# A change to a kernel

A Trainium2 kernel in raw Bass. Each change is traced through the code before it is run; then its result is given, and at the end why.

## The inputs

From the reference program:

~~~python
D_MODEL = 1024
BATCH = 1
SEQ = 128
DEPTH = 1
DEC_BATCH = 1
DEC_SEQ = 512
PAST_LEN = 128
F32 = jnp.float32
GRID_W = 64
EPS = 1e-6
FNET_W = 256
FNET_GROUPS = 4
LRU_W = 256
LRU_BLOCKS = 4
LRU_CONV = 4
LRU_C = 8.0
SC_W = 256
SC_CONV = 3
MLA_HEADS = 8
Q_LORA = 384
KV_LORA = 256
NOPE = 64
ROPE = 32
V_DIM = 64
QK_DIM = NOPE + ROPE
MLA_OUT = MLA_HEADS * V_DIM
N_FREQ = ROPE // 4
ROPE_BASE = 10000.0
ATTN_SCALE = QK_DIM ** -0.5
Q_BLOCK = 128
N_BRANCH = 4
IN_WIDTHS = (FNET_W, LRU_W, LRU_W, SC_W, SC_W, SC_W, Q_LORA, KV_LORA, ROPE)
D_IN = FNET_W + 2 * LRU_W + 3 * SC_W + Q_LORA + KV_LORA + ROPE
N_GROUPS = 4
EXP_PER_GROUP = 8
N_EXPERTS = N_GROUPS * EXP_PER_GROUP
TOP_K = 2
D_EXPERT = 256
kernel_name = 'hybrid_diffusion_prefix_trunk_step'
~~~

The reference program's inputs, by name, type and shape:

~~~text
x_prompt: float32 [1, 128, 1024]
x_sample: float32 [1, 512, 1024]
cache_ckv: float32 [1, 1, 128, 256]
cache_krope: float32 [1, 1, 128, 32]
state_rglru: float32 [1, 1, 2, 256]
c: float32 [1, 1024]
c_ctx: float32 [1024]
norm1_g: float32 [1, 1024]
norm2_g: float32 [1, 1024]
w_ada: float32 [1, 1024, 6144]
b_ada: float32 [1, 6144]
w_in: float32 [1, 1024, 2208]
lru_conv: float32 [1, 4, 256]
lru_wa: float32 [1, 2, 4, 64, 64]
lru_ba: float32 [1, 2, 256]
lru_wx: float32 [1, 2, 4, 64, 64]
lru_bx: float32 [1, 2, 256]
lru_lam: float32 [1, 2, 256]
sc_conv: float32 [1, 3, 256]
g_qa: float32 [1, 384]
w_qb: float32 [1, 384, 8, 96]
g_kva: float32 [1, 256]
w_kvb: float32 [1, 256, 8, 128]
g_qn: float32 [1, 96]
g_kn: float32 [1, 96]
w_pf: float32 [1, 256, 1024]
w_pl: float32 [1, 256, 1024]
w_ps: float32 [1, 256, 1024]
w_pm: float32 [1, 512, 1024]
w_gate: float32 [1, 1024, 4096]
w_out: float32 [1, 1024, 1024]
w_gr: float32 [1, 1024, 4]
b_gr: float32 [1, 4]
w_er: float32 [1, 1024, 32]
b_er: float32 [1, 32]
w1: float32 [1, 32, 1024, 256]
w3: float32 [1, 32, 1024, 256]
w2: float32 [1, 32, 256, 1024]
~~~

## The kernel

This version passes the check below. Parts that the changes do not touch are left out, as marked.

~~~python
from contextlib import ExitStack
import numpy as np
import concourse.bass as bass
from concourse import mybir
P = 128
D = 1024
KD = D // P
NLAT = 512
NCTX = 128
NT = NLAT + NCTX
TT = NT // P
LT = NLAT // P
# ... lines 13 to 15 left out
H = 8
NOPE, ROPE, VD = 64, 32, 64
QK = NOPE + ROPE
# ... lines 19 to 25 left out
ADA = 6 * D // P
ADA_CHUNKS = 12
NG, NE8, NE = 4, 8, 32
FE = 256
C = 80
NX = (2 * NT - 1) // C
CHUNKS = NE + NX
# ... lines 33 to 43 left out
EW = KD * 2 * FE + 2 * D
W13 = KD * 2 * FE
# ... lines 46 to 62 left out
TINY, NTINY = columns([("ss1", TT), ("ss2", TT), ("ssq", 2 * TT), ("sskr", KT), ("rs", 16), ("mhalf", 10),
                       ("sp4", 4), ("nsp4", 4), ("lm", 4), ("lr", 4), ("ls", 4), ("lp", 4), ("lq", 4), ("hb", 8),
                       ("fin", 4), ("gcol", 1), ("mx", 2), ("nmx", 2), ("rsum", 2), ("rinv", 2), ("wt", 2 * TT),
                       ("pause", 4)])
Z_NAMES = ["xl0", "xl1", "c0", "c1", "xs0", "xs1", "gl0", "gl1", "b0", "b1", "uf0", "uf1"]
FRONT = [("ada_a", 1)] + [(f"xt{k}", 1) for k in range(KD)]
# ... lines 69 to 76 stand in the diff
JOB = {n: i for i, (n, _) in enumerate(FRONT)}
def filled_count(name):
    return sum(not n.startswith("ada") for n, _ in FRONT[:JOB[name] + 1])
def drained_count(n):
# ... lines 81 to 91 stand in the diff
    with ctx:
        def sb(name, n, dt=F32):
            return ctx.enter_context(nc.sbuf_tensor(name, [P, n], dt))
        def sem(name):
            return ctx.enter_context(nc.semaphore(name))
        def view(t, at, *shape):
            v = t[:, at:at + int(np.prod(shape))]
            if len(shape) == 1:
                return v
            names = "abcd"[:len(shape)]
# ... lines 102 to 107 stand in the diff
        xg = view(r_w, TT * D, 2, D)
        wide = view(r_w, (TT + 2) * D, D)
        yab = view(r_w, 0, 2, 2, D)
# ... lines 111 to 120 left out
        y_sb = view(r_b, 0, 2, D)
        xgT = view(r_b, 2 * D, 2, KD, C)
# ... lines 123 to 131 left out
        o_tok = view(r_c, 4 * NT, TT, H * VD)
        wexp = [r_a[:, 0:EW], r_c[:, 0:EW]]
        r_t = sb("r_t", 2 * H * QK)
# ... lines 135 to 141 stand in the diff
        qkv_tok = view(r_v, 0, TT, QKV)
        v_sb = view(r_v, 0, KT, H * VD)
        kr_tok = view(sb("r_kr", KT * ROPE), 0, KT, ROPE)
# ... lines 145 to 172 left out
        scond = view(sb("scond", 2 * KD), 0, KD, 2)
        ada = view(sb("ada", ADA * 2), 0, ADA, 2)
        mod1 = view(sb("mod1", KD * 2), 0, KD, 2)
        rowsrc = view(sb("rowsrc", 8 * KD), 0, 8, KD)
        rowsT = sb("rowsT", P)
# ... lines 178 to 183 left out
        chunk_tok = ints[:, tok0:tok0 + CHUNKS]
# ... lines 185 to 200 left out
        def col(name, i=0, n=1):
            return cols[:, COLS[name][0] + i:COLS[name][0] + i + n]
# ... lines 203 to 206 left out
        def tiny(name, i=0, n=None):
            lo, hi = TINY[name]
            return tinys[:, lo + i:(lo + i + n) if n else hi]
        def spread(ap, axis, n):
            v = ap.unsqueeze(axis)
            shape = list(v.shape)
            shape[axis] = n
            return v.broadcast_to(shape)
        ident, tri = const("ident"), const("tri")
# ... lines 216 to 225 left out
        ada_used = sem("ada_used")
        filled = sem("front_filled")
# ... lines 228 to 236 left out
        s_mod1 = sem("mod1_ready")
# ... lines 238 to 252 left out
        s_kss = sem("head_squares")
        s_krs = sem("head_sums")
# ... lines 255 to 260 stand in the diff
        s_nmx = sem("max_ready")
        s_prob = sem("probs_ready")
        s_T = sem("probT_filled")
        s_pT = sem("probT_ready")
        s_V = sem("pv_filled")
        s_o = sem("o_ready")
# ... lines 267 to 294 left out
        w13_loaded = [sem(f"w13_loaded{i}") for i in range(2)]
        w2_loaded = [sem(f"w2_loaded{i}") for i in range(2)]
        xg_loaded = [sem(f"xg_loaded{i}") for i in range(2)]
        s_xT = sem("xgT_filled")
        s_xTd = sem("xgT_ready")
        s_A = sem("hidden_filled")
        s_eth = sem("expert_tanh")
        s_e1 = sem("expert_gated")
        s_hT = sem("hidden_ready")
        s_Y = sem("y_filled")
        s_ya = sem("y_half_act")
        s_yd = sem("y_half_dve")
        y_stored = [sem(f"y_stored{i}") for i in range(2)]
# ... lines 308 to 311 left out
        x_T, x_Td, x_A, x_th, x_g, x_h = (sem("x_filledT"), sem("x_readyT"), sem("x_hidden"), sem("x_tanh"),
# ... lines 313 to 317 left out
            def step(ins):
                n[0] += 1
                ins.then_inc(s, 1)
                eng.wait_ge(s, n[0])
            return step
        def take(eng, name):
            eng.wait_ge(filled, filled_count(name))
            return psum[:, JOB[name] % 4, :]
        def drain(name):
            return drained[JOB[name] % 4]
        def wait_drained(eng, *names):
            for name in names:
                eng.wait_ge(drain(name), drained_count(JOB[name]))
        def ring_wait(eng, name):
            n = USE[name]
            eng.wait_ge(ring_loaded[n % 2], 16 * (n // 2 + 1))
            return wring[n % 2]
        block = ctx.enter_context(nc.Block())
        @block.sync
        def _(sp):
            def load(name, dst, src):
                sp.dma_start(dst, src).then_inc(loaded[name], 16)
            def ring_free(name):
# ... lines 341 to 344 left out
                if before.startswith("ada"):
                    sp.wait_ge(ada_used, int(before[3:]) + 1)
                else:
                    last = {"win0": "c1", "win1": "gl1", "win2": "uf1", "dft": "fy1", "qkvA": "qkv4",
                            "qkvB": "qkv4", "wkv": "vk5", "wq": "q4"}[before]
                    sp.wait_ge(filled, filled_count(last))
            def ring(name, src):
                ring_free(name)
                n = USE[name]
                sp.dma_start(wring[n % 2][:, 0:src.shape[1]], src).then_inc(ring_loaded[n % 2], 16)
            x_dram = a["x"].rearrange("(t p) d -> p t d", p=P)
            for s in (y_stored[0], y_stored[1], x_st):
                sp.sem_inc(s, 16)
# ... lines 358 to 368 left out
            ring("ada2", a["w_ada"][2])
            ring("ada3", a["w_ada"][3])
            for i in range(3):
                ring(f"win{i}", a["w_in"][i])
# ... lines 373 to 382 stand in the diff
                sp.dma_start(wb[:, s], a["w_br"][bass.ds(m + s, 1), :, :]
                             .rearrange("a p (k n) -> (a p) k n", k=10)).then_inc(wb_loaded[s], 16)
            sp.wait_ge(s_yl, 2)
            for s in range(2):
                ring_free(f"gate{s}")
# ... lines 388 to 390 left out
            wait_drained(sp, "ct4")
            sp.dma_start(out["krope"], kr_tok[:, LT, :]).then_inc(s_out, 16)
            sp.dma_start(out["ckv"].rearrange("p (k t) -> p k t", k=2), ckvT[:, :, NLAT:NT]).then_inc(s_out, 16)
            sp.wait_ge(s_rowsT, 1)
            sp.dma_start(rows_d.rearrange("i (k p) -> (i k) p", p=P), rowsT[0:8 * KD, :]).then_inc(s_rowsd, 16)
            sp.wait_ge(s_oTd, 4)
            for s in range(2):
                sp.dma_start(wexp[s][:, 0:W13], a["w_e"][s, :, 0:W13]).then_inc(w13_loaded[s], 16)
                sp.dma_start(wexp[s][:, W13:EW], a["w_e"][s, :, W13:EW]).then_inc(w2_loaded[s], 16)
# ... lines 400 to 416 left out
            sp.dma_start(chunk_tok[0:C, 0:2], table_d.rearrange("(c p) a -> p (c a)", p=C)[:, 0:2],
                         allow_slow_non_contiguous=True) \
                .then_inc(s_tab[0], 16)
            sp.dma_start(chunk_tok[0:C, 2:CHUNKS], table_d.rearrange("(c p) a -> p (c a)", p=C)[:, 2:CHUNKS],
                         allow_slow_non_contiguous=True) \
                .then_inc(s_tab[1], 16)
            def store_y(c, s):
                sp.wait_ge(s_ya, c + (s + 3))
# ... lines 425 to 438 stand in the diff
            n_x = sp.value_load(xinfo[0:1, NX:NX + 1], min_val=0, max_val=NX)
            with sp.Fori(0, NX) as x:
                with sp.If(x < n_x):
                    sp.wait_ge(x_st, (x + 1) * 16)
                    sp.wait_ge(s_yzero, 16)
                    e = sp.value_load(xinfo[0:1, bass.ds(x, 1)], min_val=0, max_val=NE - 1)
                    sp.dma_start(wexp[0], a["w_e"][bass.ds(e, 1), :, :].rearrange("a p n -> (a p) n")) \
                        .then_inc(x_w, 16)
                    sp.dma_start(xtok_id[0:C, :], table_d.rearrange("(c p) a -> c p a", p=C)
                                 [bass.ds(x + NE, 1), :, :].rearrange("a p b -> (a p) b")).then_inc(x_idx, 16)
                    sp.wait_ge(x_yd, x + 1)
                    sp.dma_start(y_d.rearrange("(c p) d -> c p d", p=C)[bass.ds(x + NE, 1), :, :]
                                 .rearrange("a p d -> (a p) d"), y_sb[0:C, 0, :]).then_inc(x_st, 16)
# ... lines 452 to 456 left out
        def _(pe):
            mm, flip = nc.tensor.matmul, nc.tensor.transpose
            def begin(name):
                n = JOB[name]
                if n >= 4:
                    pe.wait_ge(drained[n % 4], drained_count(n - 4))
                return psum[:, n % 4, :]
# ... lines 464 to 481 stand in the diff
                o = begin(f"xt{k}")
                for t in range(TT):
                    ins = flip(o[:, t * P:(t + 1) * P], xtok[:, t, k * P:(k + 1) * P], ident)
                ins.then_inc(filled, 1)
            def wide_z(name):
                i = Z_NAMES.index(name)
                w = ring_wait(pe, f"win{i // 4}").rearrange("p (j k n) -> p j k n", j=4, k=KD)
                o = begin(name)
                for k in range(KD):
                    ins = both(o, w[:, i % 4, k, :], h1T[:, k, :], start=(k == 0), stop=(k == KD - 1))
                ins.then_inc(filled, 1)
            def lru_gates(d, j):
                for x in range(2):
# ... lines 495 to 497 left out
                    both(o, lruw[:, (d * 2 + x) * 2 + j, :], xc[:, j, :], start=True, stop=True).then_inc(filled, 1)
# ... lines 499 to 510 left out
            for t in range(TT):
# ... lines 512 to 515 left out
                ins.then_inc(filled, 1)
            wait_drained(pe, *[f"fa{t}" for t in range(TT)])
            w = ring_wait(pe, "dft").rearrange("p (t s n) -> p t s n", t=LT, s=2)
            wc = const("dftc").rearrange("p (s n) -> p s n", s=2)
            for j in range(2):
# ... lines 521 to 528 left out
                ins.then_inc(filled, 1)
            def qkv(t):
                o = begin(f"qkv{t}")
                for k in range(KD):
                    w = ring_wait(pe, "qkvA" if k < 4 else "qkvB")[:, (k % 4) * QKV:(k % 4 + 1) * QKV]
# ... lines 534 to 536 left out
                ins.then_inc(filled, 1)
            def latents_T(t):
                o = begin(f"ct{t}")
                pe.wait_ge(s_qn, t + 1)
                for i in range(CT):
                    ins = flip(o[:, i * P:(i + 1) * P], qkv_tok[:, t, i * P:(i + 1) * P], ident)
                ins.then_inc(filled, 1)
            qkv(0)
            for t in range(1, TT):
# ... lines 546 to 556 stand in the diff
                    wait_drained(pe, *[f"ct{u}" for u in range(TT)])
                    pe.wait_ge(loaded["ckv"], 16)
                w = ring_wait(pe, "wkv")[:, 0:2 * D].rearrange("p (k n) -> p k n", k=2)
                for k in range(2):
                    for n in range(2):
                        ins = mm(o[:, n * 512:(n + 1) * 512], ckvT[:, k, t * P:(t + 1) * P],
                                 w[:, k, n * 512:(n + 1) * 512], start=(k == 0), stop=(k == 1))
                ins.then_inc(filled, 1)
            def queries(t):
                o = begin(f"q{t}")
                w = ring_wait(pe, "wq")[:, 0:3 * H * QK].rearrange("p (k n) -> p k n", k=3)
# ... lines 568 to 571 left out
                ins.then_inc(filled, 1)
            def heads_T(name, n):
# ... lines 574 to 577 left out
                ins.then_inc(filled, 1)
# ... lines 579 to 603 left out
            for i, (h, t) in enumerate(UNITS):
                keys = [0, 1, 2, 3, 5] if t < LT else [4]
                pe.wait_ge(s_prob, i + 1)
                if i >= 1:
                    pe.wait_ge(s_pT, i)
                for j in range(len(keys)):
                    ins = flip(psum[:, 2, j * P:(j + 1) * P], prob[:, i % 2, j * P:(j + 1) * P], ident)
# ... lines 611 to 619 stand in the diff
                ins.then_inc(s_V, 1)
            pe.wait_ge(s_o, len(UNITS))
            for p in range(4):
                for t in range(TT):
                    ins = flip(psum[:, p, t * P:(t + 1) * P], o_tok[:, t, p * P:(p + 1) * P], ident)
# ... lines 625 to 644 left out
            wo = [ring_wait(pe, "woutA"), ring_wait(pe, "woutB")]
# ... lines 646 to 672 left out
            for t in range(TT + 1):
                for u in range(min(t + 1, TT)):
                    ins = mm(psum[:, 1, t * NE:(t + 1) * NE], tri if u == t else ones[:, :], msum[:, u, :],
                             start=(u == 0), stop=(u == min(t, TT - 1)))
            ins.then_inc(s_pre, 1)
            def hidden(w, s):
# ... lines 679 to 685 stand in the diff
                w2 = w[:, W13:EW].rearrange("p (k n) -> p k n", k=2)
                for k in range(2):
                    for n in range(2):
                        ins = mm(y[0:C, n * 512:(n + 1) * 512], hT[:, s, k, :], w2[:, k, n * 512:(n + 1) * 512],
                                 start=(k == 0), stop=(k == 1))
                return ins
            def chunk_T(s):
# ... lines 693 to 716 stand in the diff
                    pe.wait_ge(x_in, (x + 1) * 16)
                    chunk_T(0).then_inc(x_T, 1)
                    pe.wait_ge(x_Td, x + 1)
                    pe.wait_ge(x_w, (x + 1) * 16)
                    hidden(wexp[0], 0).then_inc(x_A, 1)
                    pe.wait_ge(x_h, x + 1)
                    project(wexp[0], 0, psum[:, 2, :]).then_inc(x_Y, 1)
        @block.scalar
        def _(act):
            step = stepper(act, act_step)
            A = nc.scalar.activation
            act.wait_ge(loaded["cond"], 16)
            A(scond, cond, ACT.Tanh, scale=0.5).then_inc(s_aact, 1)
            act.wait_ge(s_lam, 1)
            A(tiny("lr"), tiny("lm"), ACT.Exp, scale=-1.0).then_inc(s_aact, 1)
            act.wait_ge(loaded["x"], 16)
            for t in range(TT):
                if t:
                    act.wait_ge(s_sq1, t)
                A(sqx, xtok[:, t, :], ACT.Square, scale=D ** -0.5, accum_out=tiny("ss1", t, 1)).then_inc(s_sq1, 1)
            act.wait_ge(s_mod1, 1)
            for k in range(0, KD, 2):
                o = take(act, f"xt{k}")
                A(h1T[:, k, 0:NLAT], o[:, 0:NLAT], ACT.Identity, bias=ada[:, k, 0:1], scale=mod1[:, k, 0:1])
                A(h1T[:, k, NLAT:NT], o[:, NLAT:NT], ACT.Identity, bias=ada[:, k, 1:2],
                  scale=mod1[:, k, 1:2]).then_inc(drain(f"xt{k}"), 1)
            def copy_z(n):
                o = take(act, n)
                kind, j = n[:-1], int(n[-1])
                if kind == "xl":
                    A(xl_pad[:, j, XLAT:XLAT + NLAT], o[:, 0:NLAT], ACT.Copy)
                    A(xl_pad[:, j, XCTX:XCTX + NCTX], o[:, NLAT:NT], ACT.Copy).then_inc(drain(n), 1)
# ... lines 749 to 751 left out
                A({"gl": gl, "c": c_sb, "b": b_sb, "uf": uf}[kind][:, j, :], o[:, 0:NT], ACT.Copy) \
                    .then_inc(drain(n), 1)
            def lru_act(n):
# ... lines 755 to 758 left out
                A(lt[:, 0, :], o[:, 0:NT], ACT.Tanh, bias=tiny("hb", n, 1), scale=0.5) \
                    .then_inc(drain(f"l{d}{j}r"), 1)
                o = take(act, f"l{d}{j}i")
                A(lt[:, 1, :], o[:, 0:NT], ACT.Tanh, bias=tiny("hb", 4 + n, 1), scale=0.5) \
                    .then_inc(drain(f"l{d}{j}i"), 1)
# ... lines 764 to 766 left out
                A(lt[:, 3, :], lt[:, 2, :], ACT.Square).then_inc(s_lact, 1)
            def lru_root(n):
                act.wait_ge(s_ldve, 3 * n + 1)
                A(lt[:, 3, :], lt[:, 3, :], ACT.Sqrt, scale=0.25).then_inc(s_lact, 1)
# ... lines 771 to 777 left out
            for j in range(2):
                act.wait_ge(s_gpoly, j + 1)
                A(yf[:, j, :], yf[:, j, :], ACT.Tanh, scale=GELU_C).then_inc(s_gtanh, 1)
# ... lines 781 to 796 left out
            def keys_act(t):
# ... lines 798 to 800 left out
                A(sqbuf[:, 0:H * NOPE], o[:, 0:H * NOPE], ACT.Square).then_inc(s_kss, 1)
                A(v_sb[:, t, :], o[:, 512:1024], ACT.Copy).then_inc(drain(f"vk{t}"), 1)
            def keys_T(t):
                o = take(act, f"kt{t}")
                A(kT[0:QK, :, t * P:(t + 1) * P], o[0:QK, :].rearrange("p (h n) -> p h n", h=H), ACT.Copy) \
                    .then_inc(drain(f"kt{t}"), 1)
            def queries_act(t):
                o = take(act, f"q{t}")
                act.wait_ge(s_krs, KT + t)
                A(sqbuf[:, :], o[:, 0:H * QK], ACT.Square).then_inc(s_kss, 1)
            wait_drained(act, "ct4")
# ... lines 812 to 829 left out
            for i in range(len(UNITS)):
                if i % 2:
# ... lines 832 to 835 left out
                    A(probT[:, 1, 0:w], psum[:, 2, 0:w], ACT.Copy).then_inc(s_pT, 1)
                if i + 2 < len(UNITS):
                    exps(i + 2)
            for p in (0, 2):
                act.wait_ge(s_oT, p + 1)
                A(oT[:, p, :], psum[:, p, 0:NT], ACT.Copy).then_inc(s_oTd, 1)
            act.sem_inc(s_gth, 2)
            with act.Fori(0, KD - 1, 2) as m:
                for g in range(8):
                    act.wait_ge(s_G, m * 4 + (g + 1))
                    act.wait_ge(s_mrg, m * 4 + (g + 1))
                    A(gth[:, g % 2, :], psum[:, (2 * g) % 4, 0:NT], ACT.Tanh, scale=0.5).then_inc(s_gth, 1)
# ... lines 848 to 853 left out
            for t in range(TT):
                act.wait_ge(s_ht, t + 1)
                A(h2T[:, :, t * P:(t + 1) * P], psum[:, 2 + t % 2, :].rearrange("p (k n) -> p k n", k=KD), ACT.Copy) \
                    .then_inc(s_htd, 1)
            act.wait_ge(s_rexp, 1)
            A(r("e4"), r("e4"), ACT.Exp).then_inc(s_ract, 1)
            act.wait_ge(s_rexp, 2)
            A(r("ed"), r("ed"), ACT.Exp).then_inc(s_ract, 1)
            act.wait_ge(s_slot, 2)
            act.sem_inc(s_ya, 2)
# ... lines 864 to 883 stand in the diff
            with act.Fori(0, NX) as x:
                with act.If(x < n_x):
# ... lines 886 to 892 stand in the diff
        def _(dve):
            v = nc.vector
# ... lines 895 to 902 left out
            v.tensor_scalar(scond, scond, 0.5, None, ALU.mult).then_inc(s_scond, 1)
# ... lines 904 to 925 left out
            v.tensor_scalar(tiny("hb"), col("ba", 0, 8), 0.5, None, ALU.mult).then_inc(s_sp, 1)
            dve.wait_ge(s_set, 4)
            v.tensor_tensor(tiny("gcol")[0:NOPE, :], col("gq")[0:NOPE, :], col("gk")[0:NOPE, :], ALU.mult)
# ... lines 929 to 941 stand in the diff
            for k in range(1, KD, 2):
                o = take(dve, f"xt{k}")
                v.tensor_scalar(h1T[:, k, 0:NLAT], o[:, 0:NLAT], mod1[:, k, 0:1], ada[:, k, 0:1], ALU.mult, ALU.add)
                v.tensor_scalar(h1T[:, k, NLAT:NT], o[:, NLAT:NT], mod1[:, k, 1:2], ada[:, k, 1:2],
                                ALU.mult, ALU.add).then_inc(drain(f"xt{k}"), 1)
            def conv(src, width, taps, w, dst, lat, cx, done):
# ... lines 948 to 956 left out
                v.scalar_tensor_tensor(out=dst[:, NLAT:NT], in0=src[:, at + k:at + k + NCTX], scalar=w(k),
                                       in1=convt[:, at:at + NCTX], op0=ALU.mult, op1=ALU.add).then_inc(done, 1)
# ... lines 959 to 962 left out
            for j in range(2):
# ... lines 964 to 966 left out
                v.tensor_tensor(cs_pad[:, j, SCTX:SCTX + NCTX], o[:, NLAT:NT], c_sb[:, j, NLAT:NT], ALU.mult) \
                    .then_inc(drain(f"xs{j}"), 1)
# ... lines 969 to 976 left out
            def lru_dve(n):
# ... lines 978 to 986 left out
                if d == 0:
# ... lines 988 to 993 left out
                    dve.sem_inc(s_ldve, 1)
                else:
# ... lines 996 to 1004 left out
                    dve.sem_inc(s_ldve, 1)
# ... lines 1006 to 1017 left out
            for t in range(TT):
                o = take(dve, f"fa{t}")
                v.tensor_copy(af[:, t, :], o[:, 0:512]).then_inc(drain(f"fa{t}"), 1)
            for j in range(2):
                o = take(dve, f"fy{j}")
                v.tensor_copy(yf[:, j, :], o[:, 0:NT]).then_inc(drain(f"fy{j}"), 1)
            def latents(t):
                o = take(dve, f"qkv{t}")
                dve.wait_ge(s_ssq, t + 1)
                v.tensor_copy(qkv_tok[:, t, :], o[:, 0:QKV]).then_inc(drain(f"qkv{t}"), 1)
# ... lines 1028 to 1033 left out
            def take_latents(t):
                o = take(dve, f"ct{t}")[:, 0:CT * P].rearrange("p (i n) -> p i n", i=CT)
                v.tensor_tensor(qcT[:, :, t * P:(t + 1) * P], o[:, 0:3, :], spread(col("g_qa", 0, 3), 2, P), ALU.mult)
                v.tensor_tensor(ckvT[:, :, t * P:(t + 1) * P], o[:, 3:CT, :], spread(col("g_kva", 0, 2), 2, P),
                                ALU.mult).then_inc(drain(f"ct{t}"), 1)
# ... lines 1039 to 1042 left out
            take_latents(TT - 1)
            dve.wait_ge(s_ksq, 1)
            step(v.tensor_reduce(tiny("sskr"), rot.rearrange("p a n -> p (a n)")[:, 0:KT * ROPE]
# ... lines 1046 to 1063 stand in the diff
                    dve.wait_ge(filled, filled_count(f"kt{t - 2}"))
                dve.wait_ge(s_kss, t + 1)
                v.tensor_copy(tokbuf[:, b, :, 0:NOPE], o[:, 0:512].rearrange("p (h n) -> p h n", h=H)) \
                    .then_inc(drain(f"vk{t}"), 1)
# ... lines 1068 to 1077 left out
            def queries_dve(t):
                n = KT + t
                o, b = take(dve, f"q{t}"), n % 2
                dve.wait_ge(filled, filled_count(f"kt{n - 2}" if n - 2 < KT else f"qt{n - 2 - KT}"))
                dve.wait_ge(s_kss, n + 1)
                v.tensor_copy(tokbuf[:, b, :, :], o[:, 0:H * QK].rearrange("p (h n) -> p h n", h=H)) \
                    .then_inc(drain(f"q{t}"), 1)
# ... lines 1085 to 1090 left out
            def take_queries(t):
                o = take(dve, f"qt{t}")
                v.tensor_scalar(qT[0:QK, :, t * P:(t + 1) * P], o[0:QK, :].rearrange("p (h n) -> p h n", h=H),
                                tiny("gcol")[0:QK, :], None, ALU.mult).then_inc(drain(f"qt{t}"), 1)
# ... lines 1095 to 1109 left out
            for i, (h, t) in enumerate(UNITS):
                if i % 2 == 0:
# ... lines 1112 to 1115 left out
                    v.tensor_copy(probT[:, 0, 0:w], psum[:, 2, 0:w]).then_inc(s_pT, 1)
                if i + 2 < len(UNITS):
                    maxima(i + 2)
# ... lines 1119 to 1126 stand in the diff
            dve.sem_inc(s_mrg, 2)
            with dve.Fori(0, KD - 1, 2) as m:
                for g in range(8):
                    s, b = divmod(g, 4)
                    dve.wait_ge(s_gth, m * 4 + (g + 3))
                    dve.wait_ge(s_R, m * 4 + (g + 1))
                    v.scalar_tensor_tensor(out=acc if b == 0 else gtmp, in0=gth[:, g % 2, :], scalar=1.0,
                                           in1=psum[:, (2 * g + 1) % 4, 0:NT], op0=ALU.add, op1=ALU.mult) \
# ... lines 1135 to 1176 left out
                step(v.tensor_reduce(r("mm"), eq, AX.X, ALU.max))
                step(v.tensor_tensor(hot, eq, spread(r("mm"), 2, n), ALU.is_equal))
            step(v.tensor_reduce(r("gmax"), lg[:, :, 0:NG], AX.X, ALU.max))
            v.tensor_tensor(r3("e4", NG), lg[:, :, 0:NG], spread(r("gmax"), 2, NG), ALU.subtract).then_inc(s_rexp, 1)
# ... lines 1181 to 1184 left out
            for g in range(NG):
                v.tensor_tensor(r3("mul", NE)[:, :, g * NE8:(g + 1) * NE8], lg[:, :, NG + g * NE8:NG + (g + 1) * NE8],
                                spread(r3("og", NG)[:, :, g], 2, NE8), ALU.mult).then_inc(s_part, 1)
# ... lines 1188 to 1233 left out
            step(v.tensor_tensor(r3("cmp", NE), spread(r("incl"), 1, NX),
                                 spread(const("xio"), 2, NE), ALU.is_le))
            step(v.tensor_reduce(r("xe"), r3("cmp", NE), AX.X, ALU.add))
            step(v.tensor_scalar(r("xe"), r("xe"), float(NE - 1), None, ALU.min))
            step(v.tensor_copy(xinfo[:, 0:NX], r("xe")))
# ... lines 1239 to 1256 stand in the diff
                    gate(x_th, x + 1, x_g, x + 1, 0, x_h)
            dve.wait_ge(loaded["g2r"], 16)
# ... lines 1259 to 1267 left out
        def _(pool):
            g = nc.gpsimd
            step = stepper(pool, pool_step)
            def rstd(x, n, done, add_eps=True):
                if add_eps:
                    step(g.tensor_scalar(x, x, EPS, None, ALU.add))
                g.tensor_tensor(x, x, tiny("mhalf", 0, n), ALU.pow).then_inc(done, 1)
# ... lines 1275 to 1283 left out
            pool.wait_ge(s_mod1, 1)
# ... lines 1285 to 1340 left out
            def gather(dst, idx, done):
                pool.indirect_dma_start(dst, None, h2_d, bass.IndirectOffsetOnAxis(ap=idx, axis=0)).then_inc(done, 16)
# ... lines 1343 to 1351 left out
            with pool.Fori(2, NE - 1, 2) as c:
                for s in range(2):
                    pool.wait_ge(s_xT, c + (s - 1))
# ... lines 1355 to 1363 stand in the diff
                    pool.wait_ge(x_idx, (x + 1) * 16)
                    pause(2)
                    gather(xg[0:C, 0, :], xtok_id[0:C, :], x_in)
            for s in range(2):
                pool.wait_ge(y_stored[s], 8 * NE + 16)
# ... lines 1369 to 1404 left out
def kernel(x_prompt, x_sample, cache_ckv, cache_krope, state_rglru, c, c_ctx,
# ... lines 1406 to 1432 left out
    gate = f(w_gate)[0].reshape(KD, P, 4, KD, P)
# ... lines 1434 to 1449 left out
        "w_kv": _tiles(cat([wkvb[:, :, :NOPE].reshape(KVL, -1), wkvb[:, :, NOPE:].reshape(KVL, -1)], axis=1), None),
        "w_q": _tiles(f(w_qb)[0].reshape(QL, -1), None),
# ... lines 1452 to 1458 left out
    ins, given = {}, {}
# ... lines 1460 to 1462 left out
        ins[name] = nc.dram_tensor(f"in_{name}", list(v.shape), F32, kind="ExternalInput").ap()
# ... lines 1464 to 1470 left out
~~~

## The check

Each version is built for the chip and then run in the instruction-level simulator with its race detector on. The run must end, and the outputs must be finite and agree with the reference within bounds. A version can fail by a data race, a semaphore race, a deadlock, NaN or inf, wrong values, a read of memory that it has not written, or a refusal by the build. The simulator fills memory that was never written with NaN and refuses most reads of bytes that still belong to an earlier tile.

## Change 1, to the kernel above

~~~diff
--- before.py
+++ after.py
@@ -69,8 +69,7 @@
 FRONT += [(n, 1) for n in ("xl0", "xl1", "c0", "c1", "xs0", "xs1", "gl0", "gl1", "l00r", "l00i", "b0", "l01r", "l01i",
                            "b1", "l10r", "l10i", "uf0", "l11r", "l11i", "uf1",
                            "fa0", "fa1", "fa2", "fa3", "fa4", "fy0", "fy1",
-                           "qkv0", "qkv1", "ct0", "qkv2", "ct1", "qkv3", "ct2", "qkv4", "ct3", "ct4",
-                           "ada_b", "rt")]
+                           "qkv0", "qkv1", "ct0", "qkv2", "ct1", "qkv3", "ct2", "qkv4", "ct3", "ct4")]
 FRONT += [("vk0", 2), ("vk1", 2), ("kt0", 1), ("vk2", 2), ("kt1", 1), ("vk3", 2), ("kt2", 1), ("vk4", 2), ("kt3", 1),
           ("vk5", 2), ("kt4", 1), ("q0", 1), ("kt5", 1), ("q1", 1), ("qt0", 1), ("q2", 1), ("qt1", 1), ("q3", 1),
           ("qt2", 1), ("q4", 1), ("qt3", 1), ("qt4", 1)]
@@ -81,11 +80,12 @@
     return sum(d for i, (_, d) in enumerate(FRONT[:n + 1]) if i % 4 == n % 4)
 LAST_IN_SLOT = [drained_count(max(i for i in range(len(FRONT)) if i % 4 == s)) for s in range(4)]
 RING_USES = [f"ada{i}" for i in range(4)] + ["win0", "win1", "win2", "dft", "qkvA", "qkvB"]
-RING_USES += [f"ada{i}" for i in range(4, ADA_CHUNKS)] + ["wkv", "wq"]
+RING_USES += ["wkv", "wq"] + [f"ada{i}" for i in range(4, ADA_CHUNKS)]
 RING_USES += [f"gate{i}" for i in range(KD)] + ["woutA", "woutB"]
 USE = {n: i for i, n in enumerate(RING_USES)}
 GATE0 = USE["gate0"]
 UNITS = [(h, t) for h in range(H) for t in range(TT)]
+ROWS_UNIT = 36
 BRANCH = [(0, 2), (2, 4), (4, 6), (6, 10)]
 def build(nc, a, out):
     ctx = ExitStack()
@@ -102,6 +102,8 @@
             return v.rearrange(f"p ({' '.join(names)}) -> p {' '.join(names)}",
                                **{x: s for x, s in zip(names[1:], shape[1:])})
         psum = ctx.enter_context(nc.psum_tensor("psum", [P, 4, 1024], F32))
+        ada_o = psum[:, 3, :].rearrange("p (b n) -> p b n", b=2)[:, :, 448:480]
+        rows_o = psum[0:8 * KD, 3, ROWS_UNIT % 2 * 512 + P:ROWS_UNIT % 2 * 512 + 2 * P]
         r_w = sb("r_w", 2 * RING)
         wring = [r_w[:, 0:RING], r_w[:, RING:2 * RING]]
         h2 = view(r_w, 0, TT, D)
@@ -135,7 +137,7 @@
         uf = view(r_t, 0, 2, NT)
         tokbuf = view(r_t, 0, 2, H, QK)
         hT = view(r_t, 0, 2, 2, C)
-        gate_e = view(r_t, 4 * C, 2, C)
+        gate_e = view(r_t, 4 * C, 2, 2, C)
         sqbuf = sb("sqbuf", H * QK)
         r_v = sb("r_v", 5 * QKV)
         sqx = view(r_v, 0, D)
@@ -255,6 +257,7 @@
         s_hr = sem("head_rstd")
         s_qsc = sem("q_scaled")
         s_tok = sem("tokbuf_ready")
+        s_rt = sem("rowsT_filled")
         s_rowsT = sem("rowsT_ready")
         s_rowsd = sem("rows_stored")
         s_S = sem("scores_filled")
@@ -373,10 +376,10 @@
             ring("dft", a["dft"])
             ring("qkvA", a["w_qkv"][0])
             ring("qkvB", a["w_qkv"][1])
+            ring("wkv", a["w_kv"])
+            ring("wq", a["w_q"])
             for i in range(4, ADA_CHUNKS):
                 ring(f"ada{i}", a["w_ada"][i])
-            ring("wkv", a["w_kv"])
-            ring("wq", a["w_q"])
             def gate_weights(m, s):
                 sp.dma_start(wring[(GATE0 + s) % 2], a["w_gate"][bass.ds(m + s, 1), :, :]
                              .rearrange("a p n -> (a p) n")).then_inc(ring_loaded[(GATE0 + s) % 2], 16)
@@ -425,14 +428,26 @@
                 sp.wait_ge(s_yd, c + (s + 3))
                 sp.dma_start(y_d.rearrange("(c p) d -> c p d", p=C)[bass.ds(c + s, 1), :, :]
                              .rearrange("a p d -> (a p) d"), y_sb[0:C, s, :]).then_inc(y_stored[s], 16)
-            with sp.Fori(0, NE - 3, 2) as c:
+            def expert_part(e, s, lo, hi, done):
+                sp.dma_start(wexp[s][:, lo:hi], a["w_e"][bass.ds(e, 1), :, lo:hi].rearrange("a p n -> (a p) n")) \
+                    .then_inc(done[s], 16)
+            def next_w13(c, s):
+                sp.wait_ge(s_A, c + (s + 2))
+                expert_part(c + (s + 3), 1 - s, 0, W13, w13_loaded)
+            def next_w2(c, s):
+                sp.wait_ge(s_Y, c + (s + 1))
+                expert_part(c + (s + 2), s, W13, EW, w2_loaded)
+            next_w13(-2, 1)
+            with sp.Fori(0, NE - 5, 2) as c:
                 for s in range(2):
-                    w_next = a["w_e"][bass.ds(c + (s + 2), 1), :, :].rearrange("a p n -> (a p) n")
-                    sp.wait_ge(s_A, c + (s + 1))
-                    sp.dma_start(wexp[s][:, 0:W13], w_next[:, 0:W13]).then_inc(w13_loaded[s], 16)
-                    sp.wait_ge(s_Y, c + (s + 1))
-                    sp.dma_start(wexp[s][:, W13:EW], w_next[:, W13:EW]).then_inc(w2_loaded[s], 16)
+                    next_w2(c, s)
                     store_y(c, s)
+                    next_w13(c, s)
+            next_w2(NE - 4, 0)
+            store_y(NE - 4, 0)
+            next_w13(NE - 4, 0)
+            next_w2(NE - 4, 1)
+            store_y(NE - 4, 1)
             for s in range(2):
                 store_y(NE - 2, s)
             sp.wait_ge(s_slot, 2)
@@ -464,18 +479,17 @@
             def both(o, w, x, **flags):
                 mm(o[:, 0:NLAT], w, x[:, 0:NLAT], **flags)
                 return mm(o[:, NLAT:NT], w, x[:, NLAT:NT], **flags)
-            def modulation(o, first, last):
-                for ch in range(first, last):
-                    w = ring_wait(pe, f"ada{ch}").rearrange("p (k n) -> p k n", k=KD)
-                    for j in range(4):
-                        m = (ch - first) * 4 + j
-                        for k in range(KD):
-                            ins = mm(o[:, 2 * m:2 * m + 2], w[:, k, j * P:(j + 1) * P], scond[:, k, :],
-                                     start=(k == 0), stop=(k == KD - 1))
+            def modulation(o, m):
+                ch, j = divmod(m, 4)
+                w = ring_wait(pe, f"ada{ch}").rearrange("p (k n) -> p k n", k=KD)
+                for k in range(KD):
+                    ins = mm(o, w[:, k, j * P:(j + 1) * P], scond[:, k, :], start=(k == 0), stop=(k == KD - 1))
+                if j == 3:
                     ins.then_inc(ada_used, 1)
             o = begin("ada_a")
             pe.wait_ge(s_scond, 1)
-            modulation(o, 0, 4)
+            for m in range(16):
+                modulation(o[:, 2 * m:2 * m + 2], m)
             pe.wait_ge(loaded["consts"], 16)
             pe.wait_ge(s_xhat, TT)
             for k in range(KD):
@@ -546,11 +560,6 @@
                 qkv(t)
                 latents_T(t - 1)
             latents_T(TT - 1)
-            o = begin("ada_b")
-            modulation(o, 4, ADA_CHUNKS)
-            o = begin("rt")
-            pe.wait_ge(s_mod1, 2)
-            flip(o[0:8 * KD, 0:P], rowsrc.rearrange("p i k -> p (i k)"), ident).then_inc(filled, 1)
             def keys_values(t):
                 o = begin(f"vk{t}")
                 if t == 0:
@@ -611,9 +620,14 @@
                 ins.then_inc(s_T, 1)
                 if i + 2 < len(UNITS):
                     scores(i + 2)
-                pe.wait_ge(s_pT, i + 1)
                 if i >= 2:
                     pe.wait_ge(s_o, i - 1)
+                if i < ADA - 16:
+                    modulation(ada_o[:, i % 2, i // 2 * 2:i // 2 * 2 + 2], 16 + i)
+                if i == ROWS_UNIT:
+                    pe.wait_ge(s_mod1, 2)
+                    flip(rows_o, rowsrc.rearrange("p i k -> p (i k)"), ident).then_inc(s_rt, 1)
+                pe.wait_ge(s_pT, i + 1)
                 for j, kt in enumerate(keys):
                     ins = mm(psum[:, 3, (i % 2) * 512:(i % 2) * 512 + VD], probT[:, i % 2, j * P:(j + 1) * P],
                              v_sb[:, kt, h * VD:(h + 1) * VD], start=(j == 0), stop=(j == len(keys) - 1))
@@ -679,7 +693,7 @@
                 wv = w[:, 0:W13].rearrange("p (k n) -> p k n", k=KD)
                 for f in range(4):
                     for k in range(KD):
-                        ins = mm(psum[:, 1, f * C:(f + 1) * C], wv[:, k, f * P:(f + 1) * P], xgT[:, s, k, :],
+                        ins = mm(psum[:, 1, s * 512 + f * C:s * 512 + (f + 1) * C], wv[:, k, f * P:(f + 1) * P], xgT[:, s, k, :],
                                  start=(k == 0), stop=(k == KD - 1))
                 return ins
             def project(w, s, y):
@@ -693,24 +707,36 @@
                 for k in range(KD):
                     ins = flip(psum[:, 0, k * P:k * P + C], xg[0:C, s, k * P:(k + 1) * P], ident[0:C, 0:C])
                 return ins
+            def first_product(c, s):
+                pe.wait_ge(w13_loaded[1 - s], c * 8 + 16 * (s + 1))
+                pe.wait_ge(s_xTd, c + (s + 2))
+                hidden(wexp[1 - s], 1 - s).then_inc(s_A, 1)
+            def last_product(c, s):
+                pe.wait_ge(w2_loaded[s], c * 8 + 16)
+                pe.wait_ge(s_hT, c + (s + 1))
+                pe.wait_ge(s_ya, c + (s + 1))
+                pe.wait_ge(s_yd, c + (s + 1))
+                project(wexp[s], s, psum[:, 2 + s, :]).then_inc(s_Y, 1)
             pe.wait_ge(s_slot, 2)
             pe.wait_ge(xg_loaded[0], 16)
             chunk_T(0).then_inc(s_xT, 1)
-            with pe.Fori(0, NE - 1, 2) as c:
+            pe.wait_ge(w13_loaded[0], 16)
+            pe.wait_ge(s_xTd, 1)
+            hidden(wexp[0], 0).then_inc(s_A, 1)
+            pe.wait_ge(xg_loaded[1], 16)
+            chunk_T(1).then_inc(s_xT, 1)
+            with pe.Fori(0, NE - 3, 2) as c:
                 for s in range(2):
-                    pe.wait_ge(w13_loaded[s], c * 8 + 16)
-                    pe.wait_ge(s_xTd, c + (s + 1))
-                    hidden(wexp[s], s).then_inc(s_A, 1)
-                    pe.wait_ge(xg_loaded[1 - s], c * 8 + 16 * (s + 1))
-                    chunk_T(1 - s).then_inc(s_xT, 1)
-                    pe.wait_ge(w2_loaded[s], c * 8 + 16)
-                    pe.wait_ge(s_hT, c + (s + 1))
-                    pe.wait_ge(s_ya, c + (s + 1))
-                    pe.wait_ge(s_yd, c + (s + 1))
-                    project(wexp[s], s, psum[:, 2 + s, :]).then_inc(s_Y, 1)
+                    first_product(c, s)
+                    pe.wait_ge(xg_loaded[s], c * 8 + 32)
+                    chunk_T(s).then_inc(s_xT, 1)
+                    last_product(c, s)
+            first_product(NE - 2, 0)
+            last_product(NE - 2, 0)
+            last_product(NE - 2, 1)
             pe.wait_ge(s_ya, NE + 2)
             pe.wait_ge(s_yd, NE + 2)
-            pe.wait_ge(s_xTd, NE + 1)
+            pe.wait_ge(s_xTd, NE)
             n_x = pe.value_load(xinfo[0:1, NX:NX + 1], min_val=0, max_val=NX)
             with pe.Fori(0, NX) as x:
                 with pe.If(x < n_x):
@@ -864,20 +890,30 @@
             def take_T(s, done):
                 A(xgT[:, s, :, :], psum[:, 0, :].rearrange("p (k n) -> p k n", k=KD)[:, :, 0:C], ACT.Copy) \
                     .then_inc(done, 1)
-            def tanh_a(done):
-                A(gate_e, psum[:, 1, 0:2 * C].rearrange("p (f n) -> p f n", f=2), ACT.Tanh, scale=0.5) \
-                    .then_inc(done, 1)
+            def tanh_a(s, done):
+                A(gate_e[:, s], psum[:, 1, s * 512:s * 512 + 2 * C].rearrange("p (f n) -> p f n", f=2), ACT.Tanh,
+                  scale=0.5).then_inc(done, 1)
+            def take_y_left(c, s):
+                act.wait_ge(s_Y, c + (s + 1))
+                act.wait_ge(y_stored[s], c * 8 + 16)
+                A(y_sb[0:C, s, 0:512], psum[0:C, 2 + s, 0:512], ACT.Copy).then_inc(s_ya, 1)
             act.wait_ge(s_xT, 1)
             take_T(0, s_xTd)
-            with act.Fori(0, NE - 1, 2) as c:
+            act.wait_ge(s_A, 1)
+            tanh_a(0, s_eth)
+            act.wait_ge(s_xT, 2)
+            take_T(1, s_xTd)
+            with act.Fori(0, NE - 3, 2) as c:
                 for s in range(2):
-                    act.wait_ge(s_A, c + (s + 1))
-                    tanh_a(s_eth)
-                    act.wait_ge(s_xT, c + (s + 2))
-                    take_T(1 - s, s_xTd)
-                    act.wait_ge(s_Y, c + (s + 1))
-                    act.wait_ge(y_stored[s], c * 8 + 16)
-                    A(y_sb[0:C, s, 0:512], psum[0:C, 2 + s, 0:512], ACT.Copy).then_inc(s_ya, 1)
+                    act.wait_ge(s_A, c + (s + 2))
+                    tanh_a(1 - s, s_eth)
+                    act.wait_ge(s_xT, c + (s + 3))
+                    take_T(s, s_xTd)
+                    take_y_left(c, s)
+            act.wait_ge(s_A, NE)
+            tanh_a(1, s_eth)
+            for s in range(2):
+                take_y_left(NE - 2, s)
             for s in range(2):
                 act.wait_ge(y_stored[s], 8 * NE + 16)
             n_x = act.value_load(xinfo[0:1, NX:NX + 1], min_val=0, max_val=NX)
@@ -886,7 +922,7 @@
                     act.wait_ge(x_T, x + 1)
                     take_T(0, x_Td)
                     act.wait_ge(x_A, x + 1)
-                    tanh_a(x_th)
+                    tanh_a(0, x_th)
                     act.wait_ge(x_Y, x + 1)
                     A(y_sb[0:C, 0, :], psum[0:C, 2, :], ACT.Copy).then_inc(x_yd, 1)
         @block.vector
@@ -929,13 +965,12 @@
             dve.wait_ge(s_rstd1, 1)
             for t in range(TT):
                 v.tensor_scalar(xtok[:, t, :], xtok[:, t, :], tiny("ss1", t, 1), None, ALU.mult).then_inc(s_xhat, 1)
-            def take_modulation(name, first, n, used):
-                dve.wait_ge(ada_used, used)
-                o = psum[:, JOB[name] % 4, 0:2 * n].rearrange("p (m c) -> p m c", c=2)
-                v.tensor_tensor(ada[:, first:first + n, :], o, spread(col("b_ada", first, n), 2, 2), ALU.add) \
-                    .then_inc(drain(name), 1)
-                wait_drained(dve, name)
-            take_modulation("ada_a", 0, 16, 4)
+            def take_modulation(o, first, n, by=1):
+                return v.tensor_tensor(ada[:, first:first + n:by, :], o.rearrange("p (m c) -> p m c", c=2),
+                                       spread(col("b_ada", first, n)[:, ::by], 2, 2), ALU.add)
+            dve.wait_ge(ada_used, 4)
+            take_modulation(psum[:, JOB["ada_a"] % 4, 0:32], 0, 16).then_inc(drain("ada_a"), 1)
+            wait_drained(dve, "ada_a")
             v.scalar_tensor_tensor(out=mod1, in0=ada[:, 8:16, :], scalar=1.0, in1=spread(col("g1", 0, KD), 2, 2),
                                    op0=ALU.add, op1=ALU.mult).then_inc(s_mod1, 1)
             dve.wait_ge(s_mod1, 1)
@@ -1046,18 +1081,14 @@
                                  .rearrange("p (t n) -> p t n", n=ROPE), AX.X, ALU.add))
             v.tensor_scalar(tiny("sskr"), tiny("sskr"), 1.0 / QK, EPS, ALU.mult, ALU.add).then_inc(s_ksq, 1)
             dve.wait_ge(s_ksq, 2)
-            take_modulation("ada_b", 16, 32, ADA_CHUNKS)
-            for i in range(2):
-                for w, at_ in ((0, 16), (6, 40)):
-                    v.tensor_scalar(rowsrc[:, w + i, :], ada[:, at_:at_ + KD, i], 0.5, None, ALU.mult)
-                v.scalar_tensor_tensor(out=rowsrc[:, 2 + i, :], in0=ada[:, 32:40, i], scalar=1.0,
-                                       in1=col("g2", 0, KD), op0=ALU.add, op1=ALU.mult)
-                ins = v.tensor_copy(rowsrc[:, 4 + i, :], ada[:, 24:32, i])
-            ins.then_inc(s_mod1, 1)
-            o = take(dve, "rt")
-            v.tensor_copy(rowsT[0:8 * KD, :], o[0:8 * KD, 0:P]).then_inc(drain("rt"), 1)
-            wait_drained(dve, "rt")
-            dve.sem_inc(s_rowsT, 1)
+            def residual_rows():
+                for i in range(2):
+                    for w, at_ in ((0, 16), (6, 40)):
+                        v.tensor_scalar(rowsrc[:, w + i, :], ada[:, at_:at_ + KD, i], 0.5, None, ALU.mult)
+                    v.scalar_tensor_tensor(out=rowsrc[:, 2 + i, :], in0=ada[:, 32:40, i], scalar=1.0,
+                                           in1=col("g2", 0, KD), op0=ALU.add, op1=ALU.mult)
+                    ins = v.tensor_copy(rowsrc[:, 4 + i, :], ada[:, 24:32, i])
+                ins.then_inc(s_mod1, 1)
             def keys_dve(t):
                 o, b = take(dve, f"vk{t}"), t % 2
                 if t >= 2:
@@ -1119,8 +1150,16 @@
                 dve.wait_ge(s_prob, i + 1)
                 step(v.reciprocal(tiny("rinv", i % 2, 1), tiny("rsum", i % 2, 1)))
                 dve.wait_ge(s_V, i + 1)
+                if i in (ROWS_UNIT - 4, ROWS_UNIT - 3):
+                    dve.wait_ge(ada_used, ADA_CHUNKS)
+                    step(take_modulation(ada_o[:, i % 2, :], 16 + i % 2, 32 - i % 2, 2))
+                if i == ROWS_UNIT:
+                    dve.wait_ge(s_rt, 1)
+                    v.tensor_copy(rowsT[0:8 * KD, :], rows_o).then_inc(s_rowsT, 1)
                 v.tensor_scalar(o_tok[:, t, h * VD:(h + 1) * VD], psum[:, 3, (i % 2) * 512:(i % 2) * 512 + VD],
                                 tiny("rinv", i % 2, 1), None, ALU.mult).then_inc(s_o, 1)
+                if i == ROWS_UNIT - 3:
+                    residual_rows()
             for p in (1, 3):
                 dve.wait_ge(s_oT, p + 1)
                 v.tensor_copy(oT[:, p, :], psum[:, p, 0:NT]).then_inc(s_oTd, 1)
@@ -1239,18 +1278,25 @@
             v.tensor_copy(xinfo[:, NX:NX + 1], r("incl")[:, NE - 1:NE]).then_inc(s_slot, 1)
             def gate(tanh, n_t, gated, n_g, hs, done):
                 dve.wait_ge(tanh, n_t)
-                a_, u_ = (psum[:, 1, i * 2 * C:(i + 1) * 2 * C].rearrange("p (f n) -> p f n", f=2) for i in range(2))
-                v.scalar_tensor_tensor(out=gate_e, in0=gate_e, scalar=1.0, in1=a_, op0=ALU.add, op1=ALU.mult) \
+                a_, u_ = (psum[:, 1, hs * 512 + i * 2 * C:hs * 512 + (i + 1) * 2 * C]
+                          .rearrange("p (f n) -> p f n", f=2) for i in range(2))
+                v.scalar_tensor_tensor(out=gate_e[:, hs], in0=gate_e[:, hs], scalar=1.0, in1=a_, op0=ALU.add, op1=ALU.mult) \
                     .then_inc(gated, 1)
                 dve.wait_ge(gated, n_g)
-                v.tensor_tensor(hT[:, hs, :, :], gate_e, u_, ALU.mult).then_inc(done, 1)
+                v.tensor_tensor(hT[:, hs, :, :], gate_e[:, hs], u_, ALU.mult).then_inc(done, 1)
             dve.sem_inc(s_yd, 2)
-            with dve.Fori(0, NE - 1, 2) as c:
+            def take_y_right(c, s):
+                dve.wait_ge(s_Y, c + (s + 1))
+                dve.wait_ge(y_stored[s], c * 8 + 16)
+                v.tensor_copy(y_sb[0:C, s, 512:1024], psum[0:C, 2 + s, 512:1024]).then_inc(s_yd, 1)
+            gate(s_eth, 1, s_e1, 1, 0, s_hT)
+            with dve.Fori(0, NE - 3, 2) as c:
                 for s in range(2):
-                    gate(s_eth, c + (s + 1), s_e1, c + (s + 1), s, s_hT)
-                    dve.wait_ge(s_Y, c + (s + 1))
-                    dve.wait_ge(y_stored[s], c * 8 + 16)
-                    v.tensor_copy(y_sb[0:C, s, 512:1024], psum[0:C, 2 + s, 512:1024]).then_inc(s_yd, 1)
+                    gate(s_eth, c + (s + 2), s_e1, c + (s + 2), 1 - s, s_hT)
+                    take_y_right(c, s)
+            gate(s_eth, NE, s_e1, NE, 1, s_hT)
+            for s in range(2):
+                take_y_right(NE - 2, s)
             n_x = dve.value_load(xinfo[0:1, NX:NX + 1], min_val=0, max_val=NX)
             with dve.Fori(0, NX) as x:
                 with dve.If(x < n_x):
@@ -1355,9 +1401,7 @@
                     step_in_loop(g.tensor_copy(now_tok[s][0:C, :], chunk_tok[0:C, bass.ds(c + s, 1)]), c + (s - 1),
                                  s)
                     gather(xg[0:C, s, :], now_tok[s][0:C, :], xg_loaded[s])
-            pool.wait_ge(s_xT, NE - 1)
-            gather(xg[0:C, 0, :], chunk_tok[0:C, NE:NE + 1], xg_loaded[0])
-            pool.wait_ge(s_xT, NE + 1)
+            pool.wait_ge(s_xT, NE)
             n_x = pool.value_load(xinfo[0:1, NX:NX + 1], min_val=0, max_val=NX)
             with pool.Fori(0, NX) as x:
                 with pool.If(x < n_x):
~~~

### Trace

1. Hunks in order.
   - FRONT loses `ada_b` and `rt`. RING_USES moves `wkv`, `wq` ahead of `ada4..11`. ROWS_UNIT = 36.
   - New views `ada_o` and `rows_o` in PSUM slot 3. `gate_e` becomes two slots. New semaphore `s_rt`.
   - SP: ring order; expert loads split into `next_w13`/`next_w2`.
   - PE: `modulation` works on one column pair and runs inside attention; `hidden` writes half s of slot 1; the expert loop is pipelined one ahead.
   - ACT: `tanh_a(s)`, new prologue and tail. DVE: modulation and rows taken at units 32, 33, 36; `gate` indexed by slot.
   - Pool: the gather of chunk NE is removed; the wait becomes NE.

2. FRONT. It now has 1+8+20+7+10+22 = 68 jobs. `vk0` is job 46, `qt4` is job 67 in slot 3. `filled_count`, `drained_count` and LAST_IN_SLOT are all computed from the list, so slots and counts shift together. The lines that apply LAST_IN_SLOT are left out. The passing loop writes slot 3 in unit 0 with no slot wait between its flips and the PV product, so whatever orders slot 3 lies before the loop or in `scores`, or follows from `s_pT`. The last case would leave the new earlier write exposed, but nothing printed shows it.

3. Ring. `wkv` is use 10, `wq` 11, `ada4` 12, `ada11` 19, `gate0` still 20. `ada4` waits for `vk5`, `ada5` for `q4`, `ada6` for `ada_used` >= 5, `ada11` for >= 10, `gate0` for >= 11, `gate1` for >= 12. Can SP and PE wait on each other? Unit 3 uses m = 19, chunk 4, j = 3, giving `ada_used` = 5. Chunk 6 is first needed at unit 8, so its load is already released. Unit 31 uses m = 47 and gives 12. No printed attention wait needs a later SP instruction. The `krope` and `ckv` stores now issue after unit 31; whether a hidden attention write reuses `ckvT` is in left-out lines.

4. Modulation in PSUM. Slot 3 is two banks, 6 and 7. Unit i writes bank 6 + i%2, columns 448 + 2*(i//2); the last is 478..480. PV uses columns 0..64 of the same bank. Does `start=True` on one damage the other? The Trainium skill's PSUM page says `first_mm` clears bits of the bank and keeps data, and each group here closes before the next opens on the in-order PE. Finished modulation values therefore survive later PV groups. Can PE write while DVE reads that bank? Unit i waits `s_o >= i - 1`, which is DVE's read of unit i-2, the same bank; unit i-1 uses the other bank. Unit 2 waits 1, unit 31 waits 30.

5. DVE taking it. At i = 32 it has `s_V` >= 33 and `ada_used` >= 12. It reads bank 6 and writes `ada[:, 16:48:2]`, 16 columns; bias is `[:, ::2]` of 32, also 16. At i = 33 it writes 17:48:2, 16 columns, with 31 bias columns stepped to 16. Column i//2 of parity i%2 lands at 16+i, as needed. PE's next write of bank 6 is unit 34, needing `s_o >= 33`, which DVE gives after the read; unit 35 needs 34. Both takes go through `step`, which waits, so `residual_rows` reads finished `ada`. One PSUM input is legal.

6. Rows. `residual_rows` follows unit 33 and raises `s_mod1` to 2. PE at unit 36 waits `s_o >= 35`, then `s_mod1`, and flips into bank 6 columns 128..256 on 64 partitions. PV 36 touches columns 0..64. DVE unit 36 waits `s_V` 37 and `s_rt` 1, copies, then raises `s_o` to 37. PE's next bank-6 write, unit 38, waits 37. SP waits `s_rowsT` 1 from the copy itself. Unit 33's work depends on nothing of unit 36, so no cycle forms.

7. SP expert loads. `next_w13(-2, 1)` waits `s_A` 1 and loads expert 2 into slot 0. c = 0, s = 0: w2 of expert 2 after `s_Y` 1, w13 of expert 3 into slot 1 after `s_A` 2. Middle c = 14, s = 1: w2 of 17 after `s_Y` 16, w13 of 18 after `s_A` 17. Last loop trip c = 26, s = 1: w13 of 30 after `s_A` 29. Tail: w2 of 30, w13 of 31, w2 of 31. Each slot and part gets 16 loads, ending at 256, and each follows the last reader.

8. PE counts. `first_product(c,s)` computes expert c+s+1: c=0,s=0 waits `w13_loaded[1]` 16 and `s_xTd` 2; c=0,s=1 waits `w13_loaded[0]` 32 and 3; c=28,s=1 waits 256 and 31. `chunk_T(s)` for expert c+s+2 waits `xg_loaded[s]` 8c+32: 32 at first, 256 at last. Slot 0 was emptied, as `s_xTd >= c+s+2` was just met. Tail (30,0) waits `w13_loaded[1]` 256 and `s_xTd` 32. Transposes total 2+30 = 32, matching Pool's NE and PE's NE.

9. Slot 1 halves. Each product fills 4*80 = 320 of 512 columns. Before `hidden(n)` refills half n%2, `last_product` of n-2 waited `s_hT >= n-1`, so gate n-2 is complete. ACT's `tanh_a` for n waits `s_A`, which follows that wait, so `gate_e[n%2]` is free. Reads of the other half lie in another bank. `gate_e` occupies 320..640 of 1536 floats of `r_t`, beyond `hT`.

10. `hT[n%2]`: gate n comes after `take_y_right` of n-2, which waited `s_Y >= n-1`, closing the overwrite. `xgT[s]`: ACT waits `s_A >= c+s+2`, after hidden c+s. PSUM slot 2+s: `s_ya`, `s_yd` >= n+1 from start value 2 mean y of n-2 was taken.

11. Waiting cycle? PE order is A(1), T(2), Y(0). ACT runs tanh(1), T(2), y(0); DVE runs gate(1), y(0), with gate(0) in the prologue. Orders agree. Tail: A reaches 32, gate NE, then y 30 and 31. The extra loop uses half 0 with `hs` = 0 throughout, after PE waited `s_ya`, `s_yd` NE+2.

12. Weighing. No printed access is unordered and no count is unreachable. The riskiest new access is DVE's read of `ada_o` and `rows_o` in banks PE also writes, closed by `pe.wait_ge(s_o, i - 1)` placed ahead of the modulation. Residual risk is in the hidden slot-3 entry wait and the later `ckv` store. The forecast is a pass.

Verdict before the run: it passes the check (chance of passing: 83 in 100).

### Result

The version passed the check.

## Why change 1 passed

A near version failed with a data race:

~~~text
PsumBankConflict: PSUM bank conflict (core 0): DVE READ(psum) and the earlier PE WRITE(psum) both use PSUM bank 7, partitions 0-31, and nothing orders them: the earlier instruction is PE instruction #710 and engine DVE is only synchronized with PE instructions through #697.
Prior Instruction I-1256 :  PE Matmult out=[dt.float32@psum_set+4036:[[4096, 128], [1, 2]]] in=[dt.float32@scond_set+12:[[16, 128], [1, 2]], dt.float32@r_w_set+3328:[[8192, 128], [1, 128]]] start_tensor_calc=False stop_tensor_calc=False tile_size=(128, 128) tile_position=(0, 0) 
[cut]
~~~

From that version to this one (the hunks that bear on the fault; 3 others are left out):

~~~diff
--- before.py
+++ after.py
@@ -103,6 +103,6 @@
                                **{x: s for x, s in zip(names[1:], shape[1:])})
         psum = ctx.enter_context(nc.psum_tensor("psum", [P, 4, 1024], F32))
-        ada_o = psum[:, 3, 960:1024]
-        rows_o = psum[0:8 * KD, 3, 640:640 + P]
+        ada_o = psum[:, 3, :].rearrange("p (b n) -> p b n", b=2)[:, :, 448:480]
+        rows_o = psum[0:8 * KD, 3, ROWS_UNIT % 2 * 512 + P:ROWS_UNIT % 2 * 512 + 2 * P]
         r_w = sb("r_w", 2 * RING)
         wring = [r_w[:, 0:RING], r_w[:, RING:2 * RING]]
@@ -621,12 +621,12 @@
                 if i + 2 < len(UNITS):
                     scores(i + 2)
+                if i >= 2:
+                    pe.wait_ge(s_o, i - 1)
                 if i < ADA - 16:
-                    modulation(ada_o[:, 2 * i:2 * i + 2], 16 + i)
+                    modulation(ada_o[:, i % 2, i // 2 * 2:i // 2 * 2 + 2], 16 + i)
                 if i == ROWS_UNIT:
                     pe.wait_ge(s_mod1, 2)
                     flip(rows_o, rowsrc.rearrange("p i k -> p (i k)"), ident).then_inc(s_rt, 1)
                 pe.wait_ge(s_pT, i + 1)
-                if i >= 2:
-                    pe.wait_ge(s_o, i - 1)
                 for j, kt in enumerate(keys):
                     ins = mm(psum[:, 3, (i % 2) * 512:(i % 2) * 512 + VD], probT[:, i % 2, j * P:(j + 1) * P],
@@ -1152,11 +1151,14 @@
                 step(v.reciprocal(tiny("rinv", i % 2, 1), tiny("rsum", i % 2, 1)))
                 dve.wait_ge(s_V, i + 1)
-                v.tensor_scalar(o_tok[:, t, h * VD:(h + 1) * VD], psum[:, 3, (i % 2) * 512:(i % 2) * 512 + VD],
-                                tiny("rinv", i % 2, 1), None, ALU.mult).then_inc(s_o, 1)
-                if i == ROWS_UNIT - 4:
-                    residual_rows()
+                if i in (ROWS_UNIT - 4, ROWS_UNIT - 3):
+                    dve.wait_ge(ada_used, ADA_CHUNKS)
+                    step(take_modulation(ada_o[:, i % 2, :], 16 + i % 2, 32 - i % 2, 2))
                 if i == ROWS_UNIT:
                     dve.wait_ge(s_rt, 1)
                     v.tensor_copy(rowsT[0:8 * KD, :], rows_o).then_inc(s_rowsT, 1)
+                v.tensor_scalar(o_tok[:, t, h * VD:(h + 1) * VD], psum[:, 3, (i % 2) * 512:(i % 2) * 512 + VD],
+                                tiny("rinv", i % 2, 1), None, ALU.mult).then_inc(s_o, 1)
+                if i == ROWS_UNIT - 3:
+                    residual_rows()
             for p in (1, 3):
                 dve.wait_ge(s_oT, p + 1)
~~~

The easiest place to break was the DVE read of a PV result in slot 3 beside the new modulation matmuls. The near version put every pair in `psum[:, 3, 960:1024]`, bank 7. Its message names a PE write at `psum_set+4036`: 4036 - 3072 = 964 = 960 + 2*2, so unit 2, in `modulation`. The DVE instruction is not printed; it is likely the `o_tok` read of unit 1, also in bank 7. There the modulation stood ahead of `pe.wait_ge(s_o, i - 1)`, and that wait alone asks in unit 2 only for `s_o` >= 1, the read of unit 0 in bank 6.

The passing version changes two things together. `ada_o[:, i % 2, ...]` puts unit i's pair in that unit's PV bank, and the wait now precedes it, so `s_o` >= i-1 covers the read of unit i-2, the last unit in that bank. The DVE copies out `ada_o` at units 32 and 33 and `rows_o` at unit 36, each before that unit's `s_o` increment, so PE's later waits cover those reads too.

The deciding rule is the PSUM page's: PE and DVE may not use one bank and quadrant at once, disjoint columns included. The message applies it by bank and partitions.

On a chip. No chip run of this version is shown, and a pass in the simulator leaves that open.

The trace in hindsight. The forecast was right. Step 4 decided it: the pair's bank follows unit parity, and "Unit i waits `s_o >= i - 1`, which is DVE's read of unit i-2, the same bank". Steps 5 and 6 close the reads at units 32, 33 and 36. Step 2 left the entry into slot 3 before unit 0 to left-out lines, and step 3 did so for a later reuse of `ckvT`. The pass settles both for the simulator only.

To carry over. When PE writes are added to a PSUM slot that another engine drains in alternating banks, compute the bank of every new write and of every pending read, and check that the wait ahead of the write covers the last read of that same bank, since disjoint columns do not help.
